# A change to a kernel

A Trainium2 kernel in raw Bass. Each change is traced through the code before it is run; then its result is given, and at the end why.

## The inputs

From the reference program:

~~~python
D_MODEL = 1024
BATCH = 1
SEQ = 256
DEPTH = 1
N_META = 16
D_SSD = D_MODEL
D_CONF = D_MODEL
D_MIX = D_SSD + D_CONF
SSD_HEADDIM = 64
SSD_HEADS = D_SSD // SSD_HEADDIM
SSD_GROUPS = 4
SSD_HPG = SSD_HEADS // SSD_GROUPS
SSD_STATE = 128
SSD_CONV = 4
SSD_CHUNK = 128
D_XBC = D_SSD + 2 * SSD_GROUPS * SSD_STATE
CONF_KERNEL = 31
D_IN = D_SSD + D_XBC + SSD_HEADS + 2 * D_CONF
PEER_HEADS = 8
PEER_NKEYS = 128
PEER_EXPERTS = PEER_NKEYS * PEER_NKEYS
PEER_DKEY = 256
PEER_TOPK = 16
PEER_BLOCK = 256
EPS = 1e-5
DEPTH_2 = 2
CHUNK = 64
Q_BLOCK = 128
N_MIXERS = 3
NEG_INF = -1e30
REL_BUCKETS = 32
REL_MAX_DIST = 128
REL_HEADS = 16
D_FF = 2816
A_HEADS = 8
A_HD = 64
A_VD = 2 * A_HD
B_HEADS = 16
B_Q_RANK = 256
B_KV_RANK = 256
B_VD = 64
IDX_HEADS = 8
IDX_DIM = 64
TOPK_MAX = 256
C_Q_HEADS = 16
C_KV_HEADS = 2
C_GROUP = C_Q_HEADS // C_KV_HEADS
C_HD = 64
WINDOW = 128
WINDOW_CHUNKS = -(-WINDOW // CHUNK)
C_BEHIND = WINDOW_CHUNKS * CHUNK
_drawn_inputs = setup_inputs
def setup_inputs(seed=0):
    out = dict(first_inputs(seed))
    for name, value in second_inputs(seed + 1).items():
        if name != "x":
            out[name + "_2"] = value
    return out
def setup_inputs(seed=0):
    import zlib
    import numpy as np
    out = dict(_drawn_inputs(seed))
    spreads = {}
    factors = {'ssd_D': 2.938, 'conf_ln_b': 2.92, 'b_q_norm_2': 8.0}
    for name, (base, spread) in spreads.items():
        noise = np.random.default_rng([zlib.crc32(name.encode()), seed]).standard_normal(out[name].shape)
        drawn = base * np.exp(spread * noise) if base else spread * noise
        out[name] = __import__('jax').numpy.asarray(drawn.astype(out[name].dtype))
    for name, factor in factors.items():
        out[name] = (out[name] * factor).astype(out[name].dtype)
    return out
~~~

## The kernel

This version passes the check below. Parts that the changes do not touch are left out, as marked.

~~~python
from contextlib import ExitStack
import numpy as np
import concourse.bass as bass
from concourse import mybir
F32 = mybir.dt.float32
F32R = mybir.dt.float32r
BF16 = mybir.dt.bfloat16
U32 = mybir.dt.uint32
ALU = mybir.AluOpType
ACT = mybir.ActivationFunctionType
AX = mybir.AxisListType.X
P = 128
D = 1024
KD = D // P
SEQ = 256
META = 16
T = META + SEQ
RING = 4
FF_CHUNKS = 2816 // P
# ... lines 20 to 26 left out
HEADS = 16
# ... lines 28 to 33 left out
TILE_1 = META + P
TILE_W = TILE_1 + T
REL = 528
UW = T + P
BUCKETS = 32
GATED_AT = HEADS * TILE_W + 4 * T + TILE_W + 3 * REL + HEADS * P + HEADS
PHASES = [
# ... lines 41 to 43 left out
    ("ffn1_in", 44, 8, 44, 4), ("ffn1_out", 24, 8, 8, 4),
# ... lines 45 to 51 left out
UNIT0, OUT0, UNITS, SPLIT0 = {}, {}, {}, {}
_u = _o = _v = 0
for _name, _units, _m, _outs, _nb in PHASES:
    UNIT0[_name], OUT0[_name], UNITS[_name], SPLIT0[_name] = _u, _o, _units, _v
    assert _u % RING == 0
# ... lines 57 to 75 left out
def shape_constants():
# ... lines 77 to 91 left out
    see = [np.where(chunk[None, :w] <= chunk[META + P * t:META + P * (t + 1), None], 0, NEG)
           for t, w in ((0, TILE_1), (1, T))]
    mask = np.concatenate(see, axis=1).astype(np.float32)
    rel = np.arange(REL) - (T - 1)
    n = np.abs(rel)
    half, exact = BUCKETS // 2, BUCKETS // 4
    large = exact + (np.log(np.maximum(n, 1).astype(np.float32) / np.float32(exact))
                     / np.float32(np.log(128 / exact)) * np.float32(half - exact)).astype(np.int32)
    bucket = np.where(rel > 0, half, 0) + np.where(n < exact, n, np.minimum(large, half - 1))
    onehot = (np.arange(BUCKETS)[:, None] == bucket[None, :]).astype(np.float32)
    return con, mask, onehot
def build(nc, a, out):
    h_spill = nc.dram_tensor("h_spill", (P, KD, SEQ), F32, kind="Internal").ap()
    bias_rows = nc.dram_tensor("bias_rows", (HEADS, P * REL), F32, kind="Internal").ap()
    with ExitStack() as ctx:
        def sb(name, shape, dt=F32):
            return ctx.enter_context(nc.sbuf_tensor(name, shape, dt))
        def sem(name):
            return ctx.enter_context(nc.semaphore(name))
# ... lines 111 to 133 left out
        ps = ctx.enter_context(nc.psum_tensor("ps", [P, 8, 512], F32))
# ... lines 135 to 140 left out
        class Carve:
            def __init__(self, base, size):
                self.base, self.at, self.size = base, 0, size
            def __call__(self, *shape):
                n = int(np.prod(shape))
                v = self.base[:, self.at:self.at + n]
                self.at += n
                assert self.at <= self.size, (self.at, self.size)
# ... lines 149 to 153 left out
        def bc(v, axis, n):
            shape = list(v.shape)
            shape.insert(axis, n)
            return v.unsqueeze(axis).broadcast_to(shape)
        def at(v, i):
# ... lines 159 to 164 left out
        acc_free = sem("acc_free")
# ... lines 166 to 177 left out
                count[0] += 1
                ins.then_inc(step, 1)
                if last or count[0] > 1:
                    eng.wait_ge(step, count[0] if last else count[0] - 1)
            return link, relay
# ... lines 183 to 188 stand in the diff
                    pass
        big = sb("big", [P, P * SEQ])
        m1 = Carve(big, P * SEQ)
        glu = m1(KD, CONF_TAPS - 1 + T)
        pair_at = m1.at
        pair_a, pair_g = m1(2, T), m1(2, T)
        state_at = m1.at
        raw = m1(4, SSD_TAPS - 1 + T)
        conv = m1(4, T)
        xbc = m1(16, T)
        z = m1(KD, SEQ)
        mix = m1(16, SEQ)
        y = mix[:, 0:KD, :]
        conf = mix[:, KD:2 * KD, :]
        hw_mix = m1(KD, T)
        w_dt = m1(KD, HEADS)
        dt_rows = m1(12, T)
        dt_tok = m1(3, 2 * HEADS)
        cum = m1(3, 3 * HEADS)
        dta_rows = m1(2, HEADS * P)
# ... lines 209 to 214 stand in the diff
        cs_c = m1(2, 512)
        m1.at = pair_at
# ... lines 217 to 222 stand in the diff
        q_t = m2(16, SEQ)
        keys_t = m2(16, KEYS)
        SAFE = m2.at // SEQ // RING
        scores = m2(2, HEADS, KEYS)
        rt = Carve(router, KD * T)
# ... lines 228 to 233 left out
        ht = Carve(hots, KD * T)
        hot_b, hot_a = ht(8, P), ht(8, P)
        zeros = ht(1, P)[:, 0, :]
        m3 = Carve(big, P * SEQ)
        bias = m3(HEADS, TILE_W)
# ... lines 239 to 249 stand in the diff
        p_t0, p_t1 = m3(2, T), m3(2, SEQ + P)
        o_a = m3(KD, T)
        small = m3(1, 80)
        m3.at = top
        lat = m3(4, T)
        k_idx = m3(1, T)
        w_idx = m3(1, SEQ)
        w_tok = m3(2, 8)
        q_idx = m3(4, SEQ)
        q_abs = m3(2 * HEADS, SEQ)
        soft_b = m3(2, TILE_W)
        pb_0, pb_1 = m3(2, SEQ), m3(2, SEQ + P)
        relu = m3(2, TILE_W)
        sel = m3(1, TILE_W)
        top8 = m3(1, 16)
        small_b = m3(1, 64)
        g_b = m3(1, 2)
        v_b = m3(3, D)
        o_b = m3(KD, SEQ)
        sel_bf = sb("sel_bf", [P, TILE_W], BF16)
# ... lines 270 to 284 left out
        keys_loaded, s_mm, s_done, xn_ready = [
            sem(n) for n in ("keys_loaded", "s_mm", "s_done", "xn_ready")]
        gate_in, gate_exp, route_done, route_turned = [
            sem(n) for n in ("gate_in", "gate_exp", "route_done", "route_turned")]
        gates_mm, gated_hid, y_acc = sem("gates_mm"), sem("gated_hid"), sem("y_acc")
# ... lines 290 to 297 stand in the diff
        lam_in, lam_mm, lam_exp = sem("lam_in"), sem("lam_mm"), sem("lam_exp")
        logits_mm, soft_in, soft_exp, p_ready, p_turned, p_copied, o_mm, o_copied = [
            sem(n) for n in ("logits_mm", "soft_in", "soft_exp", "p_ready", "p_turned", "p_copied", "o_mm", "o_copied")]
        o_sq, o_stat, o_std, o_ready = sem("o_sq"), sem("o_stat"), sem("o_std"), sem("o_ready")
# ... lines 302 to 307 left out
        b_logits, b_soft_in, b_exp, b_p_ready, b_turned, b_copied, b_o_mm, b_o_ready = [
            sem(n) for n in ("b_logits", "b_soft_in", "b_exp", "b_p_ready", "b_turned", "b_copied", "b_o_mm", "b_o_ready")]
        part_mm, score_step = sem("part_mm"), sem("score_step")
        hi_done = sem("hi_done")
# ... lines 312 to 318 stand in the diff
        def part_high(eng, name, it, c):
            u = UNIT0[name] + c
            eng.wait_ge(slot_loaded[u % RING], (it + (u // RING + 1)) * 16)
            nc.scalar.activation(w_hi[:, u % RING, :], ring[:, u % RING, :], ACT.Copy).then_inc(hi_done, 1)
        def part_low(eng, name, it, c):
            u, v = UNIT0[name] + c, SPLIT0[name] + c
# ... lines 325 to 327 left out
        def column(row, tok):
            if isinstance(tok, int):
                return slot_t[:, row, tok:tok + 1]
            return slot_t[:, row, bass.ds(tok, 1)]
        CHUNKS = [(0, META), (META, P), (META + P, P)]
        @block.sync
        def _(sp):
            def load_unit(name, i, s):
# ... lines 336 to 338 left out
                sp.dma_start(ring[:, s, 0:m * c], src.rearrange("p k c -> p (k c)")).then_inc(slot_loaded[s], 16)
            def stream(name, first=0, last=None):
                u0, n = UNIT0[name], UNITS[name]
                with sp.Fori(first, last or n // RING) as it:
                    for s in range(RING):
                        sp.wait_ge(unit_done, it * RING + (u0 + s - RING + 1))
                        load_unit(name, it * RING + s, s)
            sp.dma_start(h[:, :, META:T], a["x"]).then_inc(h_loaded, 16)
            sp.dma_start(h[:, :, 0:META], a["meta"]).then_inc(h_loaded, 16)
            sp.dma_start(vec[:, :], a["vec"]).then_inc(vec_loaded, 16)
# ... lines 349 to 354 stand in the diff
            for name in ("xbc", "z", "mix_out"):
                stream(name)
            sp.wait_ge(hw_ready, 8 * NORM["peer"] + 8)
            sp.dma_start(keys_t.rearrange("p k c -> p (k c)"), a["keys"]).then_inc(keys_loaded, 16)
            sp.wait_ge(acc_free, OUT0["mix_out"] + KD)
            sp.dma_start(h_spill, h[:, :, META:T]).then_inc(h_spilled, 16)
            stream("query")
            stream("down")
            stream("up", 0, 1)
            sp.wait_ge(route_turned, 1)
            sp.wait_ge(h_spilled, 16)
# ... lines 366 to 376 stand in the diff
            for i, (part, n) in enumerate([(p, k) for p, n in (("b_lat", 4), ("b_idx", 1), ("b_uq", 9), ("b_uv", 2))
                                           for k in range(n)]):
                u = UNIT0["b_in"] + i
                sp.wait_ge(unit_done, u - RING + 1)
                load_unit(part, n, u % RING)
            for name in ("b_out", "ffn4_in", "ffn4_out"):
                stream(name)
            sp.wait_ge(acc_free, OUT0["ffn4_out"] + KD)
            sp.dma_start(out, h[:, :, META:T]).then_inc(stored, 16)
            sp.wait_ge(stored, 16)
        @block.tensor
        def _(pe):
            def acc_bank(b, n):
                return ps[:, b, 0:n]
            def whole(u_it, s, bank_out, rhs, k0=0, start=True, stop=True):
                pe.wait_ge(slot_loaded[s], u_it * 16)
                for k in range(KD):
                    last = nc.tensor.matmul(bank_out, ring[:, s, k * P:(k + 1) * P], rhs(k0 + k),
                                            start=start and k == 0, stop=stop and k == KD - 1)
                last.then_inc(unit_done, 1)
            def split(units, b, bank_out, hi, lo, m=KD, k0=0, start=True, stop=True):
                pe.wait_ge(split_done, units)
                for k in range(m):
                    w = slice(k * P, (k + 1) * P)
                    nc.tensor.matmul(bank_out, w_hi[:, b, w], hi(k0 + k), start=start and k == 0, stop=False)
                    nc.tensor.matmul(bank_out, w_hi[:, b, w], lo(k0 + k), start=False, stop=False)
                    last = nc.tensor.matmul(bank_out, ring_lo[:, b, w], hi(k0 + k), start=False, stop=stop and k == m - 1)
                last.then_inc(unit_done, 1)
# ... lines 405 to 412 left out
            def bank_wait(name, i, banks):
                o = OUT0[name] + i
                if o >= 4:
                    pe.wait_ge(acc_free, o - banks + 1 if i >= banks else o - 3 if name in ("xbc", "z") else OUT0[name])
            def straight(name, i, parts, n, banks=4):
                bank_wait(name, i, banks)
                u = UNIT0[name] + i
                split(SPLIT0[name] + i + 1, u % RING, acc_bank(i % banks, n), *parts)
            def loop_8(name, parts, n):
                u0, o0 = SPLIT0[name], OUT0[name]
                pe.wait_ge(acc_free, o0)
                with pe.Fori(0, UNITS[name] // RING) as it:
                    for s in range(RING):
                        pe.wait_ge(acc_free, it * 4 + (o0 + s - 3))
                        split(it * 4 + (u0 + s + 1), s, acc_bank(s, n), *parts)
            def loop_3(name, parts, n):
                u0, o0 = SPLIT0[name], OUT0[name]
                pe.wait_ge(acc_free, o0)
                with pe.Fori(0, UNITS[name] // 12) as it:
                    for s in range(12):
                        if s % 3 == 0:
                            pe.wait_ge(acc_free, it * 4 + (o0 + s // 3 - 3))
                        split(it * 12 + (u0 + s + 1), s % RING, acc_bank(s // 3, n), *parts,
                              m=(KD, KD, FF_CHUNKS - 2 * KD)[s % 3], k0=KD * (s % 3), start=s % 3 == 0, stop=s % 3 == 2)
            def loop_pair(name, rhs, n):
                u0, o0 = UNIT0[name], OUT0[name]
                pe.wait_ge(acc_free, o0)
                with pe.Fori(0, UNITS[name] // RING) as it:
                    for s in range(RING):
                        if s % 2 == 0:
                            pe.wait_ge(acc_free, it * 2 + (o0 + s // 2 - 1))
# ... lines 444 to 449 stand in the diff
            for k in range(KD):
                last = nc.tensor.matmul(ps[0:HEADS, 5, 0:T], w_dt[:, k, :], hw_mix[:, k, :], start=k == 0, stop=k == KD - 1)
# ... lines 452 to 457 stand in the diff
                        last = nc.tensor.transpose(ps[0:n, 6, at0:at0 + HEADS], dt_rows[0:HEADS, row, t0:t0 + n],
                                                   ident[0:HEADS, 0:HEADS])
                last.then_inc(dt_turned, 1)
            def cumulate():
# ... lines 462 to 469 left out
            def turn_chunk(c):
                t0, n = CHUNKS[c]
                pe.wait_ge(xbc_ready, 16)
                for half in range(2):
                    if c >= 1:
                        pe.wait_ge(xdt_done, 2 * (c - 1) + half + 1)
                    for i in range(4):
                        last = nc.tensor.transpose(ps[0:n, 5 + half, i * P:(i + 1) * P], xbc[:, 4 * half + i, t0:t0 + n], ident)
# ... lines 478 to 577 left out
            for t in range(2):
                for b in range(4):
                    i = 4 * t + b
                    pe.wait_ge(acc_free, OUT0["query"] + (16 if t else 4 * b + 4))
# ... lines 582 to 609 left out
            pe.wait_ge(acc_free, OUT0["ffn1_in"])
            pe.wait_ge(gated_hid, SEQ // 4)
            for b in range(4):
                nc.tensor.matmul(ps[:, b, :], zeros, bc(zeros, 1, 4), start=True, stop=False, skip_group_check=True)
            with pe.Fori(0, UNITS["up"] // RING) as it:
                for s in range(RING):
                    b = s % PARTS
                    pe.wait_ge(split_done, it * 4 + (SPLIT0["up"] + s + 1))
# ... lines 618 to 620 left out
                        for weight, part in ((w_hi, b), (w_hi, 2 + b), (ring_lo, b)):
                            last = nc.tensor.matmul(ps[:, j // 2, (j % 2) * SEQ:(j % 2 + 1) * SEQ], weight[:, s, w],
                                                    hid_parts[:, part, :], start=False, stop=False, skip_group_check=True)
                    last.then_inc(unit_done, 1)
            for b in range(4):
# ... lines 626 to 640 stand in the diff
                pe.wait_ge(hw_ready, 8 * n)
# ... lines 642 to 657 stand in the diff
            for e in range(16):
                straight("a_in", e, normed(0), T)
            for i in range(16):
                pe.wait_ge(qk_sq, i + 1)
                if i >= 2:
# ... lines 663 to 669 left out
            for half in range(2):
                for c, (t0, n) in enumerate(CHUNKS):
                    i = 3 * half + c
                    pe.wait_ge(acc_free, OUT0["a_in"] + 16 + 4 * half + 4)
                    if i >= 2:
                        pe.wait_ge(v_copied, i - 1)
                    for j in range(4):
                        last = nc.tensor.transpose(ps[0:n, 5 + i % 2, j * P:(j + 1) * P], v_a[:, 4 * half + j, t0:t0 + n], ident)
                    last.then_inc(v_turned, 1)
            def a_logits(i):
# ... lines 680 to 682 left out
                if i == 0:
                    pe.wait_ge(qk_ready, 16)
                    pe.wait_ge(acc_free, OUT0["a_out"])
# ... lines 686 to 688 left out
                nc.tensor.matmul(ps[:, b, 0:TILE_1], q[:, META:TILE_1], k[:, 0:TILE_1], start=True, stop=True)
                nc.tensor.matmul(ps[:, b, TILE_1:TILE_W], q[:, TILE_1:T], k, start=True, stop=True)
                nc.tensor.matmul(ps[0:META, b, TILE_W:TILE_W + META], q[:, 0:META], k[:, 0:META],
                                 start=True, stop=True).then_inc(logits_mm, 1)
            def a_value(hd):
# ... lines 694 to 700 left out
                nc.tensor.transpose(ps[0:META, 4, 0:META], w[0:META, TILE_W:TILE_W + META], ident[0:META, 0:META])
                nc.tensor.transpose(ps[0:META, 4, META:TILE_1], w[:, 0:META], ident)
                nc.tensor.transpose(ps[0:META, 4, TILE_1:T], w[:, TILE_1:TILE_1 + META], ident).then_inc(p_turned, 1)
                nc.tensor.transpose(ps[:, 5, 0:P], w[:, META:TILE_1], ident)
                nc.tensor.transpose(ps[:, 5, P:2 * P], w[:, TILE_1 + META:TILE_1 + META + P], ident)
                nc.tensor.transpose(ps[:, 5, 2 * P:3 * P], w[:, TILE_1 + META + P:TILE_W], ident).then_inc(p_turned, 1)
# ... lines 707 to 716 left out
                nc.tensor.matmul(o[:, TILE_1:T], v_tok[:, 2, e], p_t1[:, hd % 2, SEQ:SEQ + P], start=False, stop=True).then_inc(o_mm, 1)
# ... lines 718 to 729 left out
            for e in range(KD):
                bank_wait("a_out", e, 4)
                u = UNIT0["a_out"] + e
                whole(u // RING + 1, u % RING, acc_bank(e % 4, T), lambda k: o_a[:, k, :])
            ffn(2, 0)
            ffn(3, 0)
# ... lines 736 to 739 left out
            u, o = UNIT0["b_in"] + 4, OUT0["b_in"] + 4
# ... lines 741 to 761 left out
            pe.wait_ge(acc_free, OUT0["b_in"] + 6)
# ... lines 763 to 766 left out
            def up_q(j):
                u = UNIT0["b_in"] + 5 + j
                pe.wait_ge(slot_loaded[u % RING], (u // RING + 1) * 16)
                for b in range(4):
                    o = OUT0["b_in"] + 6 + 4 * j + b
# ... lines 772 to 781 left out
            pe.wait_ge(acc_free, OUT0["b_in"] + 10)
            for i in range(8):
# ... lines 784 to 788 left out
                nc.tensor.matmul(ps[:, b, 0:TILE_1], q[:, 0:P], k[:, 0:TILE_1], start=True, stop=True)
                nc.tensor.matmul(ps[:, b, TILE_1:TILE_W], q[:, P:SEQ], k, start=True, stop=True).then_inc(idx_mm, 1)
# ... lines 791 to 808 left out
            for c, (t0, n) in enumerate(CHUNKS):
                for half in range(2):
                    o = OUT0["b_in"] + 42 + 2 * c + half
                    pe.wait_ge(acc_free, o - 3)
                    for k in range(2):
                        last = nc.tensor.matmul(ps[0:n, (2 + 2 * c + half) % 4, :], lat[:, 2 + k, t0:t0 + n],
                                                ring[:, (u + k) % RING, half * 512:(half + 1) * 512], start=k == 0, stop=k == 1)
                    if (c, half) == (2, 1):
# ... lines 817 to 819 left out
            def b_logit(hd):
                if hd == 0:
                    pe.wait_ge(sel_ready, 1)
                    pe.wait_ge(qa_ready, 2 * HEADS)
                    pe.wait_ge(acc_free, OUT0["b_out"])
# ... lines 825 to 827 left out
                for t, (c0, n) in enumerate(((0, TILE_1), (TILE_1, T))):
# ... lines 829 to 833 left out
            def b_value(hd):
# ... lines 835 to 837 left out
                else:
                    pe.wait_ge(acc_free, OUT0["b_out"])
# ... lines 840 to 842 left out
                nc.tensor.transpose(ps[0:META, 4, P:SEQ], w[:, TILE_1:TILE_1 + META], ident).then_inc(b_turned, 1)
                nc.tensor.transpose(ps[:, 5, 0:P], w[:, META:TILE_1], ident)
                nc.tensor.transpose(ps[:, 5, P:2 * P], w[:, TILE_1 + META:TILE_1 + META + P], ident)
                nc.tensor.transpose(ps[:, 5, 2 * P:3 * P], w[:, TILE_1 + META + P:TILE_W], ident).then_inc(b_turned, 1)
# ... lines 847 to 862 left out
            for e in range(KD):
                bank_wait("b_out", e, 4)
                u = UNIT0["b_out"] + e
                whole(u // RING + 1, u % RING, acc_bank(e % 4, SEQ), lambda k: o_b[:, k, :])
            ffn(4, META)
        @block.vector
        def _(dve):
# ... lines 870 to 889 left out
            def add_pair(name, base, c0):
                for j in range(KD):
                    dve.wait_ge(unit_done, UNIT0[name] + 2 * j + 2)
                    V_.tensor_tensor(h[:, j, c0:T], ps[:, j % 2, 0:T - c0], h[:, j, c0:T], ALU.add).then_inc(acc_free, 1)
                    dve.wait_ge(acc_free, OUT0[name] + j + 1)
                    gain(base, j, c0)
            def add_three(name, base, c0):
                for e in range(UNITS[name]):
# ... lines 898 to 902 left out
                    if base is not None or e + 2 < UNITS[name]:
                        low(name, e + 2)
                    if e % 3 == 2 and base is not None:
                        dve.wait_ge(acc_free, OUT0[name] + j + 1)
                        gain(base, j, c0)
            def add_single(name, base, c0):
                for j in range(KD):
                    V_.tensor_tensor(h[:, j, c0:T], result(name, j, T - c0), h[:, j, c0:T], ALU.add).then_inc(acc_free, 1)
                    dve.wait_ge(acc_free, OUT0[name] + j + 1)
# ... lines 912 to 961 left out
            def xbc_event(i):
                s = i % 4
                V_.tensor_tensor(raw[:, s, SSD_TAPS - 1:], result("xbc", i, T), rstd[:, :], ALU.mult).then_inc(acc_free, 1)
                dve.wait_ge(acc_free, OUT0["xbc"] + i + 1)
# ... lines 966 to 974 left out
            def copy_dt():
# ... lines 976 to 979 left out
                for c in range(2):
                    V_.tensor_copy(dta_rows[:, c, :].rearrange("p (h l) -> p h l", l=P),
                                   bc(dt_tok[:, 1 + c, HEADS:2 * HEADS], 2, P)).then_inc(dta_spread, 1)
# ... lines 983 to 987 left out
            def scale_x(c):
                n = CHUNKS[c][1]
                for half in range(2):
                    dve.wait_ge(turned, (3 * c if c < 2 else 6) + half + 1)
                    V_.tensor_tensor(xdt[0:n, c, half * 512:(half + 1) * 512].rearrange("p (h d) -> p h d", d=64),
                                     ps[0:n, 5 + half, :].rearrange("p (h d) -> p h d", d=64),
                                     bc(dt_tok[0:n, c, half * 8:half * 8 + 8], 2, 64), ALU.mult).then_inc(xdt_done, 1)
            def keep_state(c):
                dve.wait_ge(state_mm, c + 1)
                for half in range(2):
                    dst = state[:, c, half * 512:(half + 1) * 512]
                    if c == 0:
                        ins = V_.tensor_copy(dst, ps[:, 5 + half, :])
                    else:
                        link(V_.tensor_tensor(dst.rearrange("p (h d) -> p h d", d=64),
                                              state[:, 0, half * 512:(half + 1) * 512].rearrange("p (h d) -> p h d", d=64),
                                              bc(cum[:, 1, 2 * HEADS + 8 * half:2 * HEADS + 8 * half + 8], 2, 64), ALU.mult))
                        ins = V_.tensor_tensor(dst, dst, ps[:, 5 + half, :], ALU.add)
                ins.then_inc(state_done, 1)
                dve.wait_ge(state_done, c + 1)
            def decay_in(i):
# ... lines 1009 to 1013 left out
                link(V_.tensor_tensor(dst, ps[:, 5 + i % 2, :].rearrange("p (r l) -> p r l", l=P),
                                      bc(cum[:, c, 4 * g:4 * g + 4], 2, P), ALU.add))
                V_.tensor_tensor(dst, dst, bc(C("causal"), 1, 4), ALU.add).then_inc(dec_in, 1)
            def decay_out(i):
                dve.wait_ge(dec_done, i + 1)
                dst = dec_l[:, i % 2, :].rearrange("p (r l) -> p r l", l=P)
                V_.tensor_tensor(dst, dst, bc(ps[:, 2 + i % 2, 0:P], 1, 4), ALU.mult).then_inc(m_done, 1)
# ... lines 1021 to 1073 left out
            for half in range(2):
                dve.wait_ge(gstd_done, half + 1)
                for g in (2 * half, 2 * half + 1):
# ... lines 1077 to 1101 left out
            def lookup(dst, place, table, pick):
                step(V_.tensor_tensor(pick, bc(place, 2, TOPK), bc(C("iota", TOPK), 1, TOPK), ALU.is_equal))
                step(V_.tensor_tensor(pick, pick, bc(table, 1, TOPK), ALU.mult))
# ... lines 1105 to 1115 left out
            for t in range(2):
                dve.wait_ge(s_done, 4 * t + 4)
                for hd in range(PEER_HEADS):
                    for half in range(2):
                        top16(top_v[:, half, :], top_i[:, half, :], scores[:, t, 2 * hd + half, :])
                    step(V_.tensor_copy(top_f[:, :, :], top_i[:, :, :]))
                    step(V_.tensor_tensor(cand, bc(top_v[:, 0, :], 2, TOPK), bc(top_v[:, 1, :], 1, TOPK), ALU.add))
# ... lines 1123 to 1137 left out
            with dve.Fori(ahead[0] // RING, UNITS["down"] // RING) as it:
# ... lines 1139 to 1144 left out
            V_.tensor_tensor(g3, g3, bc(sums, 2, TOPK), ALU.mult).then_inc(route_done, 1)
            dve.wait_ge(route_turned, 1)
            flat = slot_t.rearrange("p a t -> p (a t)")
# ... lines 1148 to 1160 left out
            dve.wait_ge(acc_free, OUT0["up"])
# ... lines 1162 to 1170 left out
            def hidden_low(it, c):
                dve.wait_ge(hid_hi_done, it * 4 + (c + 1))
                b = c % PARTS
                V_.tensor_tensor(hid_parts[:, 2 + b, :], at(hid, it * 4 + c), hid_parts[:, b, :].bitcast(F32),
# ... lines 1175 to 1177 left out
            with dve.Fori(0, UNITS["up"] // RING - 1) as it:
# ... lines 1179 to 1181 left out
            for s in range(UNITS["up"] - RING, UNITS["up"]):
                low("up", s + 2)
                if s + 2 < UNITS["up"]:
# ... lines 1185 to 1187 left out
            for j in range(KD):
                V_.tensor_tensor(h[:, j, META:T], ps[:, j // 2, (j % 2) * SEQ:(j % 2 + 1) * SEQ], h[:, j, META:T],
                                 ALU.add).then_inc(h_ready, 1)
            invert("final", META)
            dve.wait_ge(meta_loaded, 16)
# ... lines 1193 to 1200 stand in the diff
            def ffn(f, c0, base):
                g0 = FF_CHUNKS * (f - 1)
                invert(f"ffn{f}", c0)
                name = f"ffn{f}_in"
                u0 = UNIT0[name]
                with dve.Fori(0, FF_CHUNKS // 2) as it:
                    for s in range(RING):
# ... lines 1208 to 1212 left out
                        if s % 2:
                            n = g0 + p + 1
                            dve.wait_ge(acc_free, it * 4 + (OUT0[name] + s + 1))
# ... lines 1216 to 1219 left out
                            hi = at(gated_hi, it * 2 + p)[:, c0:T]
                            V_.tensor_copy(hi, up_a[:, p, c0:T]).then_inc(gated_hi_done, 1)
                            dve.wait_ge(gated_hi_done, it * 2 + n)
                            V_.tensor_tensor(at(gated_lo, it * 2 + p)[:, c0:T], up_a[:, p, c0:T], hi.bitcast(F32),
                                             ALU.subtract).then_inc(gated_ready, 1)
                add_three(f"ffn{f}_out", base, c0)
            ffn(1, 0, VEC["ln_mix"])
# ... lines 1227 to 1240 left out
            for e in range(16):
# ... lines 1242 to 1244 left out
                if e == 0:
                    dve.wait_ge(acc_free, OUT0["a_in"] + 16)
                V_.scalar_tensor_tensor(x, x, g, o_a[:, e % 8, :], ALU.mult, ALU.mult).then_inc(qk_ready, 1)
            for e in range(16, 24):
                V_.tensor_tensor(v_a[:, e - 16, :], result("a_in", e, T), rstd[:, :], ALU.mult).then_inc(acc_free, 1)
                if e + 2 < UNITS["a_in"]:
# ... lines 1251 to 1254 left out
            dve.wait_ge(bias_ready, 1)
            RANGES = ((0, TILE_1, P), (TILE_1, TILE_W, P), (TILE_W, TILE_W + META, META))
            def stat_cols(hd, m):
                return 16 + 24 * (hd % 2) + 12 * m
            def soft_start(i):
# ... lines 1260 to 1265 left out
                for r, (a0, a1, rows) in enumerate(RANGES):
                    b0 = a0 if r < 2 else META
                    ins = V_.tensor_tensor_reduce(s[0:rows, a0:a1], ps[0:rows, i % 4, a0:a1],
                                                  bias[0:rows, 8 * m + hd, b0:b0 + a1 - a0], 1.0, TAKEN, ALU.add, ALU.max,
# ... lines 1270 to 1307 left out
            ffn(2, 0, VEC["ln_ffn1"] + KD)
            ffn(3, 0, VEC["ln_mix"] + KD)
            invert("b", 0)
            o0 = OUT0["b_in"]
# ... lines 1312 to 1341 left out
            TILES = ((0, TILE_1), (TILE_1, TILE_W))
# ... lines 1343 to 1367 left out
            for c, (t0, n) in enumerate(CHUNKS):
                for half in range(2):
                    i = 2 * c + half
# ... lines 1371 to 1374 left out
                    V_.tensor_copy(v_b[0:n, c, half * 512:(half + 1) * 512], ps[0:n, (2 + i) % 4, :]).then_inc(acc_free, 1)
            link(V_.tensor_tensor(sel[:, 0, :], sel[:, 0, :], mask[:, 0, :], ALU.add))
# ... lines 1377 to 1383 left out
            def b_start(hd):
# ... lines 1385 to 1388 left out
                for t, (a0, a1) in enumerate(TILES):
                    ins = V_.tensor_tensor_reduce(soft_b[:, hd % 2, a0:a1], ps[:, hd % 4, a0:a1], bias[:, hd, a0:a1],
# ... lines 1391 to 1414 left out
            ffn(4, META, None)
        @block.scalar
        def _(act):
# ... lines 1418 to 1422 left out
            def root(norm, c0, eps_value):
                n = NORM[norm]
                act.wait_ge(stat_ready, n + 1)
                A_(std[:, c0:T], ps[:, 4, c0:T], ACT.Sqrt, bias=eps[eps_value]).then_inc(std_ready, 1)
# ... lines 1427 to 1435 left out
            act.wait_ge(dt_exp, 1)
            A_(R(3), R(2), ACT.Exp, scale=-1.0).then_inc(dt_exp, 1)
            A_(dt_rows[0:HEADS, 9, 0:1], V("a_log", 0, HEADS), ACT.Exp).then_inc(dt_exp, 1)
            act.wait_ge(dt_u, 1)
# ... lines 1440 to 1445 stand in the diff
            def xbc_silu(i):
                act.wait_ge(xconv_ready, i + 1)
                A_(xbc[:, i, :], conv[:, i % 4, :], ACT.Silu).then_inc(xbc_ready, 1)
            for e in range(16):
# ... lines 1450 to 1465 left out
            def z_silu(e):
                act.wait_ge(acc_free, OUT0["z"] + e + 1)
# ... lines 1468 to 1474 left out
            for e in range(8):
# ... lines 1476 to 1478 left out
                if e < 2:
                    n = CHUNKS[e][1]
                    act.wait_ge(turned, 3 * e + 3)
                    A_(b_tok[0:n, e, :], ps[0:n, 7, :], ACT.Copy).then_inc(btok_done, 1)
# ... lines 1483 to 1493 left out
            A_(gate_std[:, 0:2, :].rearrange("p g t -> p (g t)"), ps[:, 5, :], ACT.Sqrt, bias=eps[EPS_1]).then_inc(gstd_done, 1)
            act.wait_ge(gstat, 4)
            A_(gate_std[:, 2:4, :].rearrange("p g t -> p (g t)"), ps[:, 6, :], ACT.Sqrt, bias=eps[EPS_1]).then_inc(gstd_done, 1)
            act.wait_ge(var_mm, 1)
            A_(std[:, 0:SEQ], ps[:, 2, 256:512], ACT.Sqrt, bias=eps[EPS_1]).then_inc(cstd_done, 1)
            for k in range(KD):
                act.wait_ge(ln_in, k + 1)
                A_(mix[:, KD + k, :], conf[:, k, :], ACT.Silu, bias=V("ln_b", k), scale=V("ln_g", k)).then_inc(mix_ready, 1)
            high("query", 0)
            high("query", 1)
            squares("peer", META, acc_free, OUT0["mix_out"])
# ... lines 1505 to 1510 stand in the diff
                A_(scores[:, t, 4 * b:4 * b + 4, :].rearrange("p j k -> p (j k)"), ps[:, 5 + i % 2, :], ACT.Copy).then_inc(s_done, 1)
            def hidden(first, last):
                with act.Fori(first, last) as it:
                    for s in range(RING):
                        high("down", s + 2, it)
                        act.wait_ge(unit_done, it * RING + (UNIT0["down"] + s + 1))
                        A_(at(hid, it * RING + s), ps[:, s, 0:SEQ], ACT.Gelu).then_inc(acc_free, 1)
# ... lines 1518 to 1523 left out
            def hidden_high(it, c):
                if not (isinstance(it, int) and it * 4 + c < PARTS):
                    act.wait_ge(unit_done, it * 4 + (UNIT0["up"] + c - 1))
                A_(hid_parts[:, c % PARTS, :], at(hid, it * 4 + c), ACT.Copy).then_inc(hid_hi_done, 1)
            def hots_act(n, b, first):
# ... lines 1529 to 1534 left out
                A_(rows, rows, ACT.Relu, bias=C("ones", 1), scale=-1.0).then_inc(hot_act, 1)
# ... lines 1536 to 1544 left out
            with act.Fori(0, UNITS["up"] // RING - 1) as it:
                for s in range(RING):
                    high("up", s + 2, it)
                    hidden_high(it, s + 2)
            for s in range(UNITS["up"] - RING, UNITS["up"]):
                high("up", s + 2)
                if s + 2 < UNITS["up"]:
                    hidden_high(0, s + 2)
# ... lines 1553 to 1572 stand in the diff
                with act.Fori(0, FF_CHUNKS // 2) as it:
                    for s in range(RING):
                        high(f"ffn{f}_in", s + 2, it)
                        if s % 2 == 0:
                            p = s // 2
                            act.wait_ge(acc_free, it * 4 + (o0 + 2 * p + 1))
                            A_(up_a[:, p, c0:T], up_a[:, p, c0:T], ACT.Silu).then_inc(silu_ready, 1)
                name = f"ffn{f}_out"
                for e in range(UNITS[name]):
                    if f < 4 or e + 2 < UNITS[name]:
                        high(name, e + 2)
                    if e % 3 == 2 and f < 4:
# ... lines 1585 to 1594 stand in the diff
                high("a_in", e + 2)
                act.wait_ge(acc_free, OUT0["a_in"] + e + 1)
                A_(sq[:, e, :], q_a[:, e, :], ACT.Square).then_inc(qk_sq, 1)
            for e in range(8, 16):
                high("a_in", e + 2)
            for i in range(8, 24):
                if i >= 8:
# ... lines 1602 to 1604 left out
                    A_(o_a[:, i % 8, :], ps[:, 5 + i % 2, 0:T], ACT.Sqrt, bias=eps[EPS_2]).then_inc(qk_std, 1)
                if i < 16:
                    act.wait_ge(acc_free, OUT0["a_in"] + i + 1)
# ... lines 1608 to 1612 left out
            for half in range(2):
                for c, (t0, n) in enumerate(CHUNKS):
                    i = 3 * half + c
                    act.wait_ge(v_turned, i + 1)
                    A_(v_tok[0:n, c, half * 512:(half + 1) * 512], ps[0:n, 5 + i % 2, :], ACT.Copy).then_inc(v_copied, 1)
            def a_exp(i):
# ... lines 1619 to 1622 left out
                for r, (a0, a1, rows) in enumerate(((0, TILE_1, P), (TILE_1, TILE_W, P), (TILE_W, TILE_W + META, META))):
                    ins = A_(s[0:rows, a0:a1], s[0:rows, a0:a1], ACT.Exp, bias=small[0:rows, 0, c + 3 + r:c + 4 + r],
                             accum_out=small[0:rows, 0, c + 6 + r:c + 7 + r])
                ins.then_inc(soft_exp, 1)
            def a_copy(hd):
                act.wait_ge(p_turned, 2 * hd + 1)
                A_(p_t0[0:META, hd % 2, :], ps[0:META, 4, 0:T], ACT.Copy).then_inc(p_copied, 1)
                act.wait_ge(p_turned, 2 * hd + 2)
                A_(p_t1[:, hd % 2, :], ps[:, 5, 0:SEQ + P], ACT.Copy).then_inc(p_copied, 1)
# ... lines 1632 to 1640 left out
            for i in range(KD):
                act.wait_ge(o_stat, i + 1)
                A_(q_a[:, i, :], ps[:, 4, 0:T], ACT.Sqrt, bias=eps[EPS_2]).then_inc(o_std, 1)
            high("ffn2_in", 0)
            high("ffn2_in", 1)
            squares("ffn2", 0, acc_free, OUT0["a_out"])
            ffn(2, 0)
            ffn(3, 0)
            root("b", 0, EPS_2)
            for e in range(5):
                if e + 2 < IN_PARTS["b_in"]:
                    high("b_in", e + 2)
                act.wait_ge(acc_free, OUT0["b_in"] + e + 1)
                A_(sq[:, e, :], lat[:, e, :] if e < 4 else k_idx[:, 0, :], ACT.Square).then_inc(lat_sq, 1)
            for i, dst in enumerate((relu[:, 0, 0:T], relu[:, 1, 0:T], sel[:, 0, 0:T])):
                act.wait_ge(lat_stat, i + 1)
                A_(dst, ps[:, 4, 0:T], ACT.Sqrt, bias=eps[EPS_2]).then_inc(lat_std, 1)
            for i in range(8):
# ... lines 1659 to 1661 left out
                A_(relu[:, i % 2, :], ps[:, 6 + i % 2, 0:TILE_W], ACT.Relu, scale=0.125).then_inc(relu_done, 1)
            def head_std(hd):
# ... lines 1664 to 1666 left out
                A_(soft_b[:, hd % 2, 0:SEQ], ps[:, 4, 0:SEQ], ACT.Sqrt, bias=eps[EPS_2]).then_inc(qa_std, 1)
            for j in range(1, 10):
                if j < 9:
                    for b in range(4):
                        act.wait_ge(acc_free, OUT0["b_in"] + 6 + 4 * j + b + 1)
# ... lines 1672 to 1678 left out
            def b_exps(hd):
                act.wait_ge(b_soft_in, hd + 1)
                c = 8 * (hd % 2)
                for t, (a0, a1) in enumerate(((0, TILE_1), (TILE_1, TILE_W))):
                    s = soft_b[:, hd % 2, a0:a1]
                    ins = A_(s, s, ACT.Exp, bias=small_b[:, 0, c + 2 + t:c + 3 + t], accum_out=small_b[:, 0, c + 4 + t:c + 5 + t])
                ins.then_inc(b_exp, 1)
            def b_copy(hd):
                act.wait_ge(b_turned, 2 * hd + 1)
                A_(pb_0[0:META, hd % 2, :], ps[0:META, 4, 0:SEQ], ACT.Copy).then_inc(b_copied, 1)
                act.wait_ge(b_turned, 2 * hd + 2)
                A_(pb_1[:, hd % 2, :], ps[:, 5, 0:SEQ + P], ACT.Copy).then_inc(b_copied, 1)
# ... lines 1691 to 1697 left out
            squares("ffn4", META, acc_free, OUT0["b_out"])
            ffn(4, META)
        @block.gpsimd
        def _(pool):
# ... lines 1702 to 1705 left out
            for e in range(UNITS["conf"] + UNITS["xbc"] + 3):
                part_low(nc.gpsimd, "conf", 0, e)
            for c in range(2):
# ... lines 1709 to 1713 left out
                nc.gpsimd.tensor_tensor(xdtd[0:n, c, :].rearrange("p (h d) -> p h d", d=64),
                                        xdt[0:n, c, :].rearrange("p (h d) -> p h d", d=64),
                                        bc(cum[0:n, c, HEADS:2 * HEADS], 2, 64), ALU.mult).then_inc(xdtd_done, 1)
            for e in range(4, 8):
                part_low(nc.gpsimd, "z", 0, e)
            for i in range(8):
# ... lines 1720 to 1724 left out
                nc.gpsimd.tensor_tensor(cs_c[:, i % 2, :].rearrange("p (r l) -> p r l", l=P),
                                        ecs[:, i % 2, :].rearrange("p (r l) -> p r l", l=P),
                                        bc(xbc[:, 12 + g, t0:t0 + P], 1, 4), ALU.mult).then_inc(cs_done, 1)
            def distances(n, tok, b, first):
                if not first:
                    pool.wait_ge(hot_abs, n - 1)
                keys = slot_t[:, 0, tok:tok + 4] if isinstance(tok, int) else slot_t[:, 0, bass.ds(tok, 4)]
                nc.gpsimd.tensor_tensor(diff[:, b, :, :], bc(C("iota"), 1, 4), bc(keys, 2, P),
                                        ALU.subtract).then_inc(hot_diff, 1)
            pool.wait_ge(slots_ready, 1)
            distances(0, 0, 0, True)
            distances(1, 4, 1, True)
# ... lines 1737 to 1742 stand in the diff
    k, n = w.shape
    return w.reshape(k // P, P, n // P, P).transpose(2, 1, 0, 3)
def two_units(w):
    k, n = w.shape
    return w.reshape(2, k // P // 2, P, n // P, P).transpose(3, 0, 2, 1, 4).reshape(2 * n // P, P, k // P // 2, P)
# ... lines 1748 to 1753 left out
def layout(i):
# ... lines 1755 to 1771 left out
    for n, wi, wo in ((1, "ffn1", 0), (2, "ffn2", 0), (3, "ffn1", 1), (4, "ffn2", 1)):
        c = cols(f[f"{wi}_wi_2"][wo])
        a[f"ffn{n}_in"] = np.stack([c[:FF_CHUNKS], c[FF_CHUNKS:]], 1).reshape(2 * FF_CHUNKS, P, KD, P)
        a[f"ffn{n}_out"] = three_units(f[f"{wi}_wo_2"][wo])
# ... lines 1776 to 1785 left out
    a["rel"] = f["rel_bias_2"]
# ... lines 1787 to 1796 left out
    a["con"], a["mask"], a["onehot"] = shape_constants()
# ... lines 1798 to 1810 left out
~~~

## The check

Each version is built for the chip and then run in the instruction-level simulator with its race detector on. The run must end, and the outputs must be finite and agree with the reference within bounds. A version can fail by a data race, a semaphore race, a deadlock, NaN or inf, wrong values, a read of memory that it has not written, or a refusal by the build. The simulator fills memory that was never written with NaN and refuses most reads of bytes that still belong to an earlier tile.

## Change 1, to the kernel above

~~~diff
--- before.py
+++ after.py
@@ -183,6 +183,8 @@
         NORM = {n: i for i, n in enumerate(["mix", "peer", "final", "ffn1", "a", "ffn2", "ffn3", "b", "ffn4"])}
         w_heads = sb("w_heads", [P, KD, 8])
         slot_t = sb("slot_t", [P, 3, SEQ])
+        onehot = slot_t[0:BUCKETS, :, :].rearrange("p a t -> p (a t)")[:, 0:REL]
+        rel_w = slot_t[0:BUCKETS, :, :].rearrange("p a t -> p (a t)")[:, REL:REL + HEADS]
         with nc.sbuf_tensor("before", [P, GATED_AT], F32):
             with nc.sbuf_tensor("gated_hi", [P, FF_CHUNKS, T], F32R) as gated_hi:
                 with nc.sbuf_tensor("gated_lo", [P, FF_CHUNKS, T], F32R) as gated_lo:
@@ -209,6 +211,7 @@
         xdt = m1(3, D)
         b_tok = m1(2, GROUPS * P)
         ecs, dec_l = m1(2, 512), m1(2, 512)
+        m1_end = m1.at
         m1.at = state_at
         state = m1(2, D)
         m1.at = pair_at
@@ -217,6 +220,8 @@
         gate_std = m1(GROUPS, SEQ)
         gate_rstd = gate_std
         xdtd = Carve(sq[:, :, :].rearrange("p k t -> p (k t)"), KD * T)(2, D)
+        u_rows = big[0:HEADS, P * SEQ - REL:P * SEQ]
+        assert m1_end <= P * SEQ - REL
         hid = big[:, :].rearrange("p (i t) -> p i t", t=SEQ)
         m2 = Carve(big, P * SEQ)
         m2.at = P * SEQ - HEADS * (SEQ + KEYS + 2 * KEYS)
@@ -239,11 +244,6 @@
         up_a, up_b = m3(2, T), m3(2, T)
         mask = m3(1, TILE_W)
         top = m3.at
-        u_rows = m3(2, REL)
-        onehot = m3(1, REL)
-        bias_cols = m3(HEADS, P)
-        rel_w = m3(1, HEADS)
-        m3.at = top
         q_a, k_a, v_a = m3(KD, T), m3(KD, T), m3(KD, T)
         v_tok = m3(3, D)
         soft = m3(4, TILE_W + META)
@@ -290,8 +290,8 @@
         slots_ready = sem("slots_ready")
         hot_dve, hot_act, hot_diff, hot_abs = [sem(n) for n in ("hot_dve", "hot_act", "hot_diff", "hot_abs")]
         meta_loaded = sem("meta_loaded")
-        rel_loaded, cols_ready, u_mm, u_copied, bias_loaded, bias_ready = [
-            sem(n) for n in ("rel_loaded", "cols_ready", "u_mm", "u_copied", "bias_loaded", "bias_ready")]
+        rel_loaded, u_mm, u_copied, u_spread, mask_loaded, bias_loaded, bias_ready = [
+            sem(n) for n in ("rel_loaded", "u_mm", "u_copied", "u_spread", "mask_loaded", "bias_loaded", "bias_ready")]
         silu_ready, gated_ready = sem("silu_ready"), sem("gated_ready")
         qk_sq, qk_stat, qk_std, qk_ready, v_turned, v_copied = [
             sem(n) for n in ("qk_sq", "qk_stat", "qk_std", "qk_ready", "v_turned", "v_copied")]
@@ -312,7 +312,6 @@
         split_done = sem("split_done")
         hid_hi_done, hid_split, h_spilled, h_back, xn_raw, gated_raw, gated_hi_done, hwf_ready = [
             sem(n) for n in ("hid_hi_done", "hid_split", "h_spilled", "h_back", "xn_raw", "gated_raw", "gated_hi_done", "hwf_ready")]
-        u_stored = [sem("u_stored_0"), sem("u_stored_1")]
         def hid_sq(k):
             return glu[:, k, 0:SEQ]
         block = ctx.enter_context(nc.Block())
@@ -349,6 +348,8 @@
             sp.dma_start(con[:, :], a["con"]).then_inc(con_loaded, 16)
             sp.dma_start(w_heads[:, :, :].rearrange("p k c -> p (k c)"), a["w_heads"]).then_inc(con_loaded, 16)
             sp.dma_start(w_dt.rearrange("p k c -> p (k c)"), a["w_dt"]).then_inc(wdt_loaded, 16)
+            sp.dma_start(onehot, a["onehot"]).then_inc(rel_loaded, 16)
+            sp.dma_start(rel_w, a["rel"]).then_inc(rel_loaded, 16)
             for s in range(RING):
                 load_unit("conf", s, s)
             stream("conf", 1)
@@ -366,11 +367,14 @@
             sp.dma_start(h[:, :, META:T], h_spill).then_inc(h_back, 16)
             sp.dma_start(h[:, :, 0:META], a["meta_2"]).then_inc(meta_loaded, 16)
             stream("up", 1)
+            stream("ffn1_in", 0, 1)
             sp.wait_ge(y_acc, 1)
-            sp.dma_start(mask[:, 0, :], a["mask"]).then_inc(rel_loaded, 16)
-            sp.dma_start(onehot[0:BUCKETS, 0, :], a["onehot"]).then_inc(rel_loaded, 16)
-            sp.dma_start(rel_w[0:BUCKETS, 0, :], a["rel"]).then_inc(rel_loaded, 16)
-            stream("ffn1_in")
+            sp.dma_start(mask[:, 0, :], a["mask"]).then_inc(mask_loaded, 16)
+            sp.wait_ge(u_spread, 16)
+            skewed = bias_rows[:, P - 1:P - 1 + P * (REL - 1)].rearrange("h (q r) -> q h r", r=REL - 1)
+            sp.dma_start(bias[:, :, 0:TILE_1], skewed[:, :, P:P + TILE_1]).then_inc(bias_loaded, 16)
+            sp.dma_start(bias[:, :, TILE_1:TILE_W], skewed[:, :, 0:T]).then_inc(bias_loaded, 16)
+            stream("ffn1_in", 1)
             stream("ffn1_out")
             for name in ("a_in", "a_out", "ffn2_in", "ffn2_out", "ffn3_in", "ffn3_out"):
                 stream(name)
@@ -444,6 +448,11 @@
                         whole(it + (u0 // RING + 1), s, acc_bank(s // 2, n), rhs, k0=KD * (s % 2),
                               start=s % 2 == 0, stop=s % 2 == 1)
             pe.wait_ge(con_loaded, 32)
+            pe.wait_ge(rel_loaded, 32)
+            for half in range(2):
+                last = nc.tensor.matmul(ps[0:HEADS, 6 + half, 0:REL // 2], rel_w, onehot[:, half * (REL // 2):(half + 1) * (REL // 2)],
+                                        start=True, stop=True)
+            last.then_inc(u_mm, 1)
             stats("mix", 0)
             pe.wait_ge(hwf_ready, 8)
             pe.wait_ge(wdt_loaded, 16)
@@ -452,6 +461,7 @@
             last.then_inc(dt_mm, 1)
             def turn_dt():
                 pe.wait_ge(dt_done, 1)
+                pe.wait_ge(u_copied, 2)
                 for c, (t0, n) in enumerate(CHUNKS):
                     for i, row in enumerate((10, 11)):
                         at0 = (2 * c + i) * HEADS
@@ -626,15 +636,6 @@
                 last = nc.tensor.matmul(ps[:, b, :], zeros, bc(zeros, 1, 4), start=False, stop=True, skip_group_check=True)
             last.then_inc(y_acc, 1)
             stats("final", META)
-            def bias_row(hd):
-                pe.wait_ge(cols_ready, 1)
-                for half in range(2):
-                    if hd >= 1:
-                        pe.wait_ge(u_copied, hd)
-                    last = nc.tensor.matmul(ps[:, 5 + half, 0:REL // 2], bias_cols[0:BUCKETS, hd, :],
-                                            onehot[0:BUCKETS, 0, half * (REL // 2):(half + 1) * (REL // 2)],
-                                            start=True, stop=True)
-                last.then_inc(u_mm, 1)
             def ffn(f, c0):
                 n = NORM[f"ffn{f}"]
                 stats(f"ffn{f}", c0)
@@ -642,16 +643,7 @@
                 loop_8(f"ffn{f}_in", normed(c0), T - c0)
                 pe.wait_ge(gated_ready, FF_CHUNKS * f)
                 gated = (lambda k: gated_hi[:, k, c0:T], lambda k: gated_lo[:, k, c0:T])
-                if f > 1:
-                    loop_3(f"ffn{f}_out", gated, T - c0)
-                    return
-                for e in range(UNITS["ffn1_out"]):
-                    if e % 3 == 0:
-                        pe.wait_ge(acc_free, OUT0["ffn1_out"] + max(e // 3 - 3, 0))
-                    split(SPLIT0["ffn1_out"] + e + 1, e % RING, acc_bank(e // 3 % 4, T), *gated,
-                          m=(KD, KD, FF_CHUNKS - 2 * KD)[e % 3], k0=KD * (e % 3), start=e % 3 == 0, stop=e % 3 == 2)
-                    if e < HEADS:
-                        bias_row(e)
+                loop_3(f"ffn{f}_out", gated, T - c0)
             ffn(1, 0)
             stats("a", 0)
             pe.wait_ge(hw_ready, 8 * NORM["a"])
@@ -1193,8 +1185,6 @@
             for j in range(KD):
                 V_.scalar_tensor_tensor(h[:, j, META:T], h[:, j, META:T], V("norm_final", j), rstd[:, META:T],
                                         ALU.mult, ALU.mult).then_inc(h_ready, 1)
-            dve.wait_ge(rel_loaded, 48)
-            V_.tensor_copy(bias_cols[0:BUCKETS, :, :], bc(rel_w[0:BUCKETS, 0, :], 2, P)).then_inc(cols_ready, 1)
             dve.wait_ge(h_ready, 16)
             for k in range(KD):
                 gain(VEC["ln_ffn1"], k, 0)
@@ -1440,6 +1430,11 @@
             A_(R(7), R(4), ACT.Ln).then_inc(dt_log, 1)
             high("conf", 0)
             high("conf", 1)
+            act.wait_ge(u_mm, 1)
+            for half in range(2):
+                A_(u_rows[:, half * (REL // 2):(half + 1) * (REL // 2)], ps[0:HEADS, 6 + half, 0:REL // 2], ACT.Copy).then_inc(u_copied, 1)
+            act.wait_ge(u_copied, 2)
+            act.dma_start(bias_rows.rearrange("h (q r) -> h q r", r=REL), bc(u_rows, 1, P)).then_inc(u_spread, 16)
             def conf_sigmoid(j):
                 act.wait_ge(acc_free, OUT0["conf"] + 2 * j + 2)
                 A_(pair_g[:, j % 2, :], pair_g[:, j % 2, :], ACT.Sigmoid).then_inc(sig_ready, 1)
@@ -1505,6 +1500,7 @@
             root("peer", META, EPS_1)
             for e in range(16):
                 high("query", e + 2)
+            act.wait_ge(u_spread, 16)
             for i in range(8):
                 t, b = i // 4, i % 4
                 act.wait_ge(s_mm, i + 1)
@@ -1553,20 +1549,6 @@
             squares("final", META, h_ready, 0)
             root("final", META, EPS_1)
             squares("ffn1", 0, h_ready, 8)
-            def store_bias_row(hd):
-                act.wait_ge(u_mm, hd + 1)
-                if hd >= 2:
-                    act.wait_ge(u_stored[hd % 2], 16 * (hd // 2))
-                A_(u_rows[:, hd % 2, 0:REL // 2], ps[:, 5, 0:REL // 2], ACT.Copy)
-                A_(u_rows[:, hd % 2, REL // 2:REL], ps[:, 6, 0:REL // 2], ACT.Copy).then_inc(u_copied, 1)
-                act.wait_ge(u_copied, hd + 1)
-                act.dma_start(bias_rows[hd].rearrange("(q r) -> q r", r=REL), u_rows[:, hd % 2, :]).then_inc(u_stored[hd % 2], 16)
-            def load_bias():
-                act.wait_ge(u_stored[0], 16 * HEADS // 2)
-                act.wait_ge(u_stored[1], 16 * HEADS // 2)
-                skewed = bias_rows[:, P - 1:P - 1 + P * (REL - 1)].rearrange("h (q r) -> q h r", r=REL - 1)
-                act.dma_start(bias[:, :, 0:TILE_1], skewed[:, :, P:P + TILE_1]).then_inc(bias_loaded, 16)
-                act.dma_start(bias[:, :, TILE_1:TILE_W], skewed[:, :, 0:T]).then_inc(bias_loaded, 16)
             def ffn(f, c0):
                 root(f"ffn{f}", c0, EPS_2)
                 o0 = OUT0[f"ffn{f}_in"]
@@ -1585,10 +1567,6 @@
                         j = e // 3
                         act.wait_ge(acc_free, OUT0[name] + j + 1)
                         A_(sq[:, j, 0:T], h[:, j, 0:T], ACT.Square).then_inc(sq_ready, 1)
-                    if f == 1 and 1 <= e <= HEADS:
-                        store_bias_row(e - 1)
-                    if f == 1 and e == HEADS + 3:
-                        load_bias()
             ffn(1, 0)
             root("a", 0, EPS_2)
             for e in range(8):
@@ -1737,6 +1715,7 @@
             with pool.Fori(1, SEQ // 8) as it:
                 distances(it * 2, it * 8, 0, False)
                 distances(it * 2 + 1, it * 8 + 4, 1, False)
+            pool.wait_ge(mask_loaded, 16)
             pool.wait_ge(bias_loaded, 32)
             nc.gpsimd.tensor_tensor(bias[:, :, :], bias[:, :, :], bc(mask[:, 0, :], 1, HEADS), ALU.add).then_inc(bias_ready, 1)
 def column_blocks(w):
~~~

### Trace

1. Hunks in order.
- Views `onehot` and `rel_w` on `slot_t`, partitions 0:32, columns 0:528 and 528:544.
- `m1_end` recorded. `u_rows` becomes the last 528 columns of `big`, partitions 0:16, with an assert.
- The old m3 carves of `u_rows`, `onehot`, `bias_cols`, `rel_w` go.
- Semaphores: `cols_ready` and the two `u_stored` go, `u_spread` and `mask_loaded` come.
- SP: table loads at the start; four `ffn1_in` units before the `y_acc` wait; mask and bias loads after it.
- PE: two matmuls into banks 6 and 7 at the start; `turn_dt` waits `u_copied`; `bias_row` goes; ffn 1 uses `loop_3`.
- DVE: the `bias_cols` copy goes.
- ACT: two copies, one spreading DMA, a `u_spread` wait before the scores; `store_bias_row` and `load_bias` go.
- Pool: an extra `mask_loaded` wait.

2. Views on `slot_t`. Each partition holds 3*256 = 768 elements and 528 + 16 = 544 are taken, so both fit. The table DMAs write partitions 0:32 in full and increment `rel_loaded` to 32 in total. PE waits 32 before its first read, so neither DMA's partial count can satisfy it. The Trainium skill's page on DMA warns about intermediate semaphore values; here only the full sum of both is used. The real slots are filled in the router, around `pe`'s transposes that give `route_turned`; those stand behind the new matmuls in PE order. The writers are in left-out lines, but `distances` waits `slots_ready` and nothing printed touches `slot_t` earlier.

3. Does `u_rows` collide with m1? Carve sums: glu 8*302 = 2416; pairs 1088 → 3504; raw 1100 → 4604; conv 1088 → 5692; xbc 4352 → 10044; z 2048 → 12092; mix 4096 → 16188; hw_mix 2176 → 18364; w_dt 128 → 18492; dt_rows 3264 → 21756; dt_tok 96 → 21852; cum 144 → 21996; dta_rows 4096 → 26092; xdt 3072 → 29164; b_tok 1024 → 30188; ecs and dec_l 2048 → 32236. The limit is 32768 - 528 = 32240. The assert holds with four elements to spare. `state`, `cs_c` and `gate_std` start back at 3504 or 2416 and stay low.

4. Does m2 overwrite `u_rows` during the DMA? m2 starts at 32768 - 16*(256+384) = 22528; q_t ends 26624, keys_t 28672, scores 32768. The scores of the second tile cover 32240 and up. Their writer is ACT, and `act.wait_ge(u_spread, 16)` stands before the loop over `s_mm`. DVE works on scores only after `s_done`. `hid` units 125 to 127 also reach that tail, but `hidden` is later ACT work. Closed by that wait.

5. The matmuls. `rel_w` [32,16] as stationary and `onehot` [32,264] as moving give [16,264], one bank each for halves 0 and 1; 264 is under 512. The result is u[h, r] = rel[bucket(r), h], the row that the removed code produced on all 128 partitions with a broadcast weight column. Same F32 operands, so no precision change. Each is a single start/stop group.

6. Banks 6 and 7. ACT reads both after `u_mm` reaches 1, which rides on the second matmul; the TensorE page of the Trainium skill has matmuls completing in program order, so the first is finished too. Next writes: `stats("mix")` leads to `ps[:, 4]` in `root`, and dt goes to bank 5. `turn_dt` writes bank 6 and now waits `u_copied` 2. Bank 7 is used for `b_tok` by `turn_chunk`, whose wait is `xbc_ready` 16, given by ACT after its u copies. The call order in lines 478 to 577 is left out; the conf and xbc accumulators shown are banks 0 to 3. No printed line reaches 6 or 7 earlier.

7. Is there a cycle? PE's first step needs only SP loads issued before any SP wait in this stretch. ACT waits `u_mm` after `dt_log` and `high("conf", 0..1)`; these need PE's stats and dt matmul, which precede `turn_dt`, plus conf units 0 and 1. `turn_dt` waits `dt_done` and `u_copied`; ACT's copies wait for nothing that follows `turn_dt`. No cycle.

8. ACT copies and DMA. Halves 0:264 and 264:528 fill `u_rows` entirely; `act.wait_ge(u_copied, 2)` precedes the DMA, so same-engine completion is covered. The source `bc(u_rows, 1, P)` is [16,128,528] with step 0 in the middle; partitions remain dim 0, and the DMA page allows a source to repeat. The target `"h (q r) -> h q r"` is [16,128,528] in DRAM, every element once. There are 2048 runs of 2112 bytes, 128 per engine over 16 engines, far below 65,535. DMA issue from ACT existed before.

9. Reads back. `skewed` spans 127 to 127 + 128*527 = 67583, under 128*528 = 67584. Slices reach P + TILE_1 = 272 and T = 272, under 527. SP waits `u_spread` 16 before both, so the DRAM write has landed.

10. Is `bias` free when SP now loads it? It occupies 0:6656 of `big`, which carried `hid` units 0 to 25. The wait `y_acc` 1 rides on the closing matmul after all "up" matmuls. Those consume `hid_parts`, made by ACT and DVE from `hid`; the exact wait is in lines 618 to 620, left out. From unit 2 on `hidden_high` also waits `unit_done`: ACT's read of unit c+2 waits for PE's units up to c. The DVE partner subtracts into the same rotating parts that PE reads. In ffn 1, `up_a` and `up_b` sit at 6656:7744 and mask at 7744:8160, clear of bias. Gated tensors start at GATED_AT = 6656+1088+416+1584+2048+16 = 11808, also clear. `q_a` starts at 8160. No overlap.

11. SP stream split. `stream("ffn1_in", 0, 1)` is one trip with four units; its last wait is `unit_done` u0, all "up" units complete. Then `stream("ffn1_in", 1)` runs trips 1 to 10, 44/4 = 11 in all. Slot counts are unbroken, and `y_acc` needs no ffn1 unit. The bias DMAs do not stall the queue on a later semaphore.

12. `loop_3("ffn1_out")`: 24/12 = 2 trips. Trip 0, s = 0 waits o0 - 3 (after o0 itself), s = 9 waits o0; trip 1, s = 0 waits o0 + 1, s = 9 waits o0 + 4. Bank s//3 is reused after its evacuation. Split counts are it*12 + u0 + s + 1; 12 is a multiple of RING, m is 8, 8, 6. Equal to the removed unrolled loop.

13. Removed waits. No printed use of `cols_ready`, `u_stored` or `bias_cols` remains. Banks 5 and 6 lose their ffn1 use, which only relaxes matters. DVE's direct mask read for `sel` follows its `bias_ready` wait, and Pool gives `bias_ready` after `mask_loaded` 16 and `bias_loaded` 32, so both are covered. Pool's add comes after its last `distances`.

14. No fault is found in the printed lines. The riskiest access is the tail of `big`: m1 misses it by four elements, and the score writes are held by `act.wait_ge(u_spread, 16)`. Second is the early use of bank 6, closed by `pe.wait_ge(u_copied, 2)`. Residual doubt rests on left-out early users of bank 7 and of `slot_t`. The forecast is a pass.

Verdict before the run: it passes the check (chance of passing: 86 in 100).

### Result

The version passed the check. It also gave the right result on a Trainium2 chip.

## Why change 1 passed

A near version failed with a data race:

~~~text
RaceCondition: Single-core race (core 0)
WRITE(big) without proper synchronization with prior op READ(big) that updates u_spread to 16, but this WRITE only waited on u_spread >= 0. The prior op is SDMA packets on HWDGE queue of Activation (qActDynamicHW) engines 0,1,2,3,4,5,6,7,8,9,10,11,12,13,14,15 (#0 on engine 0).
Prior Instruction I-11101 : ACT DMACopy wait:S[u_copied]>=2 out=[dt.float32@bias_rows_set:[[528, 2048], [1, 1], [1, 528]]] in=[dt.float32@big_set+32240:[[32768, 16], [0, 128], [1, 528]]] queue=qActDynamicHW mode=Copy oob_is_err=True cce_op=AluOpType.bypass single_packet=False ant_dge_precooked=False  update:S[u_spread]+=16
[cut]
~~~

From that version to this one:

~~~diff
--- before.py
+++ after.py
@@ -1501,4 +1501,5 @@
             for e in range(16):
                 high("query", e + 2)
+            act.wait_ge(u_spread, 16)
             for i in range(8):
                 t, b = i // 4, i % 4
~~~

The risk is the tail of `big`. `u_rows` takes columns 32240 to 32768 on partitions 0:16, and the ACT-issued DMA to `bias_rows` reads it asynchronously. `m1` stops at 32236, so the mixer buffers miss it by four elements. The router does not: `scores` runs from 28672 to 32768. Score copy 6 (tile 1, entries 8 to 11 of the 16 along the `HEADS` axis) covers 31744 to 32256, and copy 7 covers 32256 to 32768, so both overwrite the DMA source.

Issuing the DMA earlier on ACT's queue does not show that it has finished reading. The Trainium skill's page on DMA makes the completion semaphore, at its full 16, the ordering available to a kernel author. `act.wait_ge(u_spread, 16)` before the score loop supplies it.

The near version differs only by that line. Its message names a READ of `big_set+32240` by the ACT DMA, and a WRITE that "only waited on u_spread >= 0". The writing instruction is cut off; it is likely score copy 6, the first to reach column 32240. SP's own `sp.wait_ge(u_spread, 16)` protects the later bias loads, not ACT's score writes. Later `hid` writes to the tail come after the ACT wait.

The trace in hindsight. The forecast was right. Step 4 decided it: it found that `scores` covers the DMA source and closed this with the `u_spread` wait, which is the line that the near version lacks. Step 3's sum of 32236 and step 8's 2048 runs of 2112 bytes recount correctly, and the message shows the same base 32240 and the same 2048 runs. Steps 2, 6 and 10 rested partly on left-out lines: the writers of `slot_t`, the callers that reach bank 7, and the waits behind the `hid` parts. The pass settles those doubts for the simulator; the right result on the chip shows one good run.

To carry over. When a staging buffer moves into shared space and a DMA drains it, find every later writer of those columns, and check that each is ordered after the DMA's read, here by its full completion count, even on the engine that issued the DMA.
